# A change to a kernel

A Trainium2 kernel in raw Bass. Each change is traced through the code before it is run; then its result is given, and at the end why.

## The inputs

From the reference program:

~~~python
D_MODEL = 1024
BATCH = 1
SEQ = 512
DEPTH = 1
DEC_BATCH = 1
DEC_SEQ = 2048
PAST_LEN = 128
D_PLE = 256
RW_HEADS = 8
RW_HEAD_DIM = 64
RW_WIDTH = RW_HEADS * RW_HEAD_DIM
W_LORA = 64
A_LORA = 64
RW_CONV_COLS = 3 * RW_WIDTH + 2 * W_LORA + A_LORA
DA_HEADS = 4
DA_QK_DIM = 64
DA_V_DIM = 2 * DA_QK_DIM
DA_WIDTH = DA_HEADS * DA_V_DIM
MIX_WIDTH = RW_WIDTH + DA_WIDTH
IN_COLS = RW_CONV_COLS + RW_WIDTH + 4 * DA_WIDTH
CONV_WIDTH = 3
Q_BLOCK = 128
NORM_EPS = 1e-6
LN_X_EPS = 64e-5
KK_EPS = 1e-12
ALIBI_MAX_BIAS = 8.0
kernel_name = 'hybrid_rwkv7_diffattn_encoder'
_drawn_inputs = setup_inputs
def setup_inputs(seed: int = 0) -> dict:
    key = jax.random.key(seed)
    ks = jax.random.split(key, 32)
    f32 = jnp.float32
    def nrm(k, shape, s):
        return s * jax.random.normal(k, shape, f32)
    return {
        'x_prompt': nrm(ks[0], (BATCH, SEQ, D_MODEL), 1.0),
        'x_sample': nrm(ks[1], (DEC_BATCH, DEC_SEQ, D_MODEL), 1.0),
        'p_prompt': nrm(ks[2], (DEPTH, BATCH, SEQ, D_PLE), 1.0),
        'p_sample': nrm(ks[3], (DEPTH, DEC_BATCH, DEC_SEQ, D_PLE), 1.0),
        'norm_pre': 1.0 + nrm(ks[4], (DEPTH, D_MODEL), 0.05),
        'w_in': nrm(ks[5], (DEPTH, D_MODEL, IN_COLS), D_MODEL ** -0.5),
        'w_out': nrm(ks[6], (DEPTH, MIX_WIDTH, D_MODEL), MIX_WIDTH ** -0.5),
        'rw_conv_w': jnp.array([0.25, 1.0, 0.25], f32)[None, :, None]
                     + nrm(ks[7], (DEPTH, CONV_WIDTH, RW_CONV_COLS), 0.05),
        'rw_conv_b': nrm(ks[8], (DEPTH, RW_CONV_COLS), 0.01),
        'rw_w0': nrm(ks[9], (DEPTH, 2, RW_WIDTH), 1.0) - 0.5,
        'rw_w_up': nrm(ks[10], (DEPTH, 2, W_LORA, RW_WIDTH), 0.5 * W_LORA ** -0.5),
        'rw_a0': nrm(ks[11], (DEPTH, RW_WIDTH), 0.1),
        'rw_a_up': nrm(ks[12], (DEPTH, A_LORA, RW_WIDTH), 0.5 * A_LORA ** -0.5),
        'rw_k_k': 0.85 + nrm(ks[13], (DEPTH, RW_WIDTH), 0.05),
        'rw_k_a': 1.0 + nrm(ks[14], (DEPTH, RW_WIDTH), 0.05),
        'rw_r_k': nrm(ks[15], (DEPTH, RW_HEADS, RW_HEAD_DIM), 0.1),
        'rw_ln_g': 1.0 + nrm(ks[16], (DEPTH, RW_WIDTH), 0.05),
        'rw_ln_b': nrm(ks[17], (DEPTH, RW_WIDTH), 0.01),
        'da_q_norm': 1.0 + nrm(ks[18], (DEPTH, 2, DA_QK_DIM), 0.05),
        'da_k_norm': 1.0 + nrm(ks[19], (DEPTH, 2, DA_QK_DIM), 0.05),
        'da_lambda': nrm(ks[20], (DEPTH, 4, DA_QK_DIM), 0.1),
        'da_subln': 1.0 + nrm(ks[21], (DEPTH, DA_V_DIM), 0.05),
        'ple_proj': nrm(ks[22], (DEPTH, D_PLE, D_MODEL), D_PLE ** -0.5),
        'ple_norm': 1.0 + nrm(ks[23], (DEPTH, D_MODEL), 0.05),
        'ple_gate_w': nrm(ks[24], (DEPTH, D_MODEL, D_MODEL), D_MODEL ** -0.5),
        'ple_gate_b': nrm(ks[25], (DEPTH, D_MODEL), 0.01),
    }
def setup_inputs(seed=0):
    import zlib
    import numpy as np
    out = dict(_drawn_inputs(seed))
    spreads = {}
    factors = {'rw_conv_b': 8.0,
     'rw_a0': 3.01,
     'rw_k_k': 43.654,
     'rw_ln_g': 3.323,
     'rw_ln_b': 35.426,
     'da_q_norm': 4.342,
     'da_k_norm': 4.274,
     'da_subln': 4.184,
     'ple_norm': 2.705,
     'ple_gate_b': 35.044}
    for name, (base, spread) in spreads.items():
        noise = np.random.default_rng([zlib.crc32(name.encode()), seed]).standard_normal(out[name].shape)
        drawn = base * np.exp(spread * noise) if base else spread * noise
        out[name] = __import__('jax').numpy.asarray(drawn.astype(out[name].dtype))
    for name, factor in factors.items():
        out[name] = (out[name] * factor).astype(out[name].dtype)
    return out
~~~

## The kernel

This version passes the check below. Parts that the changes do not touch are left out, as marked.

~~~python
import concourse.bass as bass
from concourse import mybir
from contextlib import ExitStack
F32 = mybir.dt.float32
ALU = mybir.AluOpType
ACT = mybir.ActivationFunctionType
AX = mybir.AxisListType
D_MODEL = 1024
D_PLE = 256
RW_HEADS, RW_DIM = 8, 64
RW_WIDTH = RW_HEADS * RW_DIM
LORA = 64
CONV_COLS = 3 * RW_WIDTH + 3 * LORA
DA_HEADS, DA_DIM = 4, 64
DA_WIDTH = DA_HEADS * 2 * DA_DIM
IN_COLS = CONV_COLS + RW_WIDTH + 4 * DA_WIDTH
P = 128
# ... lines 18 to 21 left out
SLOPES = [2.0 ** (-8.0 * (h + 1) / DA_HEADS) for h in range(DA_HEADS)]
class Phase:
# ... lines 24 to 32 left out
    def sb(self, name, shape):
        return self.ctx.enter_context(self.nc.sbuf_tensor(f"{self.name}_{name}", shape, F32))
    def banks(self, name, n):
        return [self.ctx.enter_context(self.nc.psum_tensor(f"{self.name}_{name}{i}", [P, 512], F32)) for i in range(n)]
# ... lines 37 to 41 left out
        self.eng, self.sem, self.base, self.n = eng, sem, base, 0
# ... lines 43 to 47 left out
def project_phase(nc, tokens, x_blocks, norm_pre, w_in, q_gain, k_gain, ident_d, conv_in, q_kT, v_tok, gates):
    BT = 256
    NB = tokens // BT
    NM = (CONV_COLS + P - 1) // P
    LAST = CONV_COLS - (NM - 1) * P
    with Phase(nc, "pj") as ph:
# ... lines 54 to 62 left out
        ident = ph.sb("ident", [P, P])
# ... lines 64 to 112 left out
                sp.sem_inc(s["passed"], 1)
# ... lines 114 to 120 left out
        def _(act):
            act.sem_inc(s["cm_evac"], 2)
            act.sem_inc(s["tm_act"], 4)
            act.sem_inc(s["conv_stored"], 32)
            act.sem_inc(s["tok_stored"], 48)
            def x_stats(n, first=False):
# ... lines 127 to 130 left out
                for t in range(2):
                    if t:
                        act.wait_ge(s["x_squared"], n * 2 + 1)
                    nc.scalar.activation(junk[:, :], x[:, t, :], ACT.Square, accum_out=xs[:, t, 0:1]).then_inc(s["x_squared"], 1)
                act.wait_ge(s["x_mean"], n + 1)
                nc.scalar.activation(xs[:, :, 1], xs[:, :, 0], ACT.Sqrt).then_inc(s["x_root"], 1)
            def body(b, par, more):
                if more:
                    x_stats(b + 1)
                for m in range(NM):
                    rows = LAST if m == NM - 1 else P
# ... lines 142 to 144 left out
                    nc.scalar.copy(conv_out[0:rows, m, :], cm[m % 2][0:rows, 0:BT]).then_inc(s["cm_evac"], 1)
                for t in range(2):
                    for g in range(5):
# ... lines 148 to 150 left out
                        if g < 2:
                            if g == 0:
                                act.wait_ge(s["tr_ready"], b * 8 + 4 + (0 if t == 0 else (6 if more else 2)))
                            nc.scalar.copy(qk[:, g * 512:g * 512 + 512], src).then_inc(s["tm_act"], 1)
                            if g == 1:
                                act.wait_ge(s["tm_act"], b * 10 + n + 5)
                                act.wait_ge(s["x_squared"], b * 2 + (4 if more else 2))
# ... lines 158 to 165 left out
                        else:
                            nc.scalar.activation(tok_out[:, g - 2, t, :], src, ACT.Tanh, scale=0.5).then_inc(s["tm_act"], 1)
# ... lines 168 to 170 left out
        def _(dve):
            dve.sem_inc(s["tr_evac"], 2)
            dve.sem_inc(s["tm_dve"], 4)
            dve.sem_inc(s["x_step"], 2)
            dve.sem_inc(s["qk_step"], 2)
            dve.sem_inc(s["qk_stored"], 32)
# ... lines 177 to 182 left out
            def x_norm(n):
                dve.wait_ge(s["x_squared"], n * 2 + 2)
                nc.vector.tensor_scalar(xs[:, :, 0], xs[:, :, 0], 1.0 / D_MODEL, NORM_EPS, ALU.mult, ALU.add).then_inc(s["x_mean"], 1)
# ... lines 186 to 191 left out
                dve.sem_inc(s["x_step"], 1)
            def x_evac(n, par, base):
                for t in range(2):
                    for hf in range(2):
                        dve.wait_ge(s["tr_ready"], base + 2 * t + hf + 1)
# ... lines 197 to 200 left out
            def body(b, par, more):
# ... lines 202 to 205 left out
                def qk_norm(t):
                    dve.wait_ge(s["qk_squared"], b * 2 + t + 1)
                    nc.vector.tensor_reduce(qs[:, 0, :], junk[:, :].rearrange("p (g d) -> p g d", d=DA_DIM), AX.X, ALU.add).then_inc(s["qk_step"], 1)
                    dve.wait_ge(s["qk_step"], b * 2 + t + 3)
                    nc.vector.tensor_scalar(qs[:, 0, :], qs[:, 0, :], 1.0 / DA_DIM, NORM_EPS, ALU.mult, ALU.add).then_inc(s["qk_mean"], 1)
# ... lines 211 to 224 left out
                def gate(t):
                    for g in (3, 4):
                        n = 5 * t + g
                        dve.wait_ge(s["tm_act"], b * 10 + n + 5)
                        nc.vector.scalar_tensor_tensor(tok_out[:, g - 2, t, :], tok_out[:, g - 2, t, :], 1.0,
                                                       tm[(10 * par + n) % 4][:, :], ALU.add, ALU.mult).then_inc(s["tm_dve"], 1)
# ... lines 231 to 237 left out
            dve.wait_ge(s["const"], 32)
# ... lines 239 to 241 left out
        def _(pe):
            pe.wait_ge(s["const"], 32)
            def x_transpose(n, base):
                for t in range(2):
                    pe.wait_ge(s["xn_ready"], n * 2 + t + 1)
                    for hf in range(2):
                        pe.wait_ge(s["tr_evac"], base + 2 * t + hf + 1)
# ... lines 249 to 252 left out
            def body(b, par, more):
# ... lines 254 to 256 left out
                for m in range(NM):
                    rows = LAST if m == NM - 1 else P
# ... lines 259 to 295 left out
def vector_table(nc, rows, psum, eng_dma, sem, conv_w, conv_b, w0, a0, k_k, k_a, r_k):
# ... lines 297 to 307 left out
    for at, v in ((T_A0, a0[0]), (T_KK, k_k[0]), (T_KA, k_a[0])):
# ... lines 309 to 311 left out
def prepare_phase(nc, tokens, conv_in, packs, w_up, a_up, ident_d, vectors, table):
    BT = 512
    NB = tokens // BT
    NQ = BT // P
    G = RW_WIDTH // P
    with Phase(nc, "pr") as ph:
        rows = ph.sb("rows", [T_END, P])
# ... lines 319 to 321 left out
        ident = ph.sb("ident", [P, P])
        pair = ph.sb("pair", [P, 2])
        halo = ph.sb("halo", [P, NB, 2])
        zero = ph.sb("zero", [P, 14])
# ... lines 326 to 350 left out
        def _(sp):
            sp.dma_start(ident[:, :], ident_d).then_inc(s["const"], 16)
# ... lines 353 to 355 left out
            sp.dma_start(wup[:, :], w_up[0].rearrange("d r c -> (d r) c")).then_inc(s["const"], 16)
            sp.dma_start(aup[:, :], a_up[0]).then_inc(s["const"], 16)
            pads = conv_in.rearrange("(m p) t -> p m t", p=P)
            for c in (0, tokens + 1):
                sp.dma_start(pads[:, :, c], zero[:, :], allow_slow_non_contiguous=True).then_inc(s["pads"], 16)
# ... lines 361 to 373 left out
            for i in range(2):
                sp.wait_ge(s[f"stored{i}"], NB * 32 + 16)
        @block.gpsimd
        def _(pool):
            nc.gpsimd.memset(rows[:, :], 0.0).then_inc(s["rows0"], 1)
            nc.gpsimd.memset(zero[:, :], 0.0).then_inc(s["rows0"], 1)
# ... lines 380 to 391 left out
        def _(act):
            act.sem_inc(s["tz"], 1)
            act.wait_ge(s["step"], 6)
            def first(g, b, par, slot, src, dst, m):
                rws = LORA if m == 13 else P
                return nc.scalar.activation(dst[0:rws, slot, :], src[0:rws, slot, 1:BT + 1], ACT.Identity,
                                            bias=table[0:rws, T_BIAS + m:T_BIAS + m + 1],
                                            scale=table[0:rws, T_CONV + 14 + m:T_CONV + 14 + m + 1])
            with act.Fori(0, NB) as b:
# ... lines 401 to 409 left out
                def finish(g):
# ... lines 411 to 414 left out
                    for d in range(2):
                        nc.scalar.activation(th[i][:, d, :], lg[i][d][:, :], ACT.Tanh, scale=0.5,
                                             bias=half[:, 4 * d + g:4 * d + g + 1]).then_inc(s["th_ready"], 1)
                    nc.scalar.activation(th[i][:, 2, :], lg[i][2][:, :], ACT.Tanh, scale=0.5,
                                         bias=half[:, 8 + g:9 + g]).then_inc(s["th_ready"], 1)
                    act.wait_ge(s["conv_done"], b * 4 + g + 3)
                    nc.scalar.activation(sq[i][:, :], cc[i][:, 1, :], ACT.Square, scale=nkk[:, g:g + 1]).then_inc(s["sq_ready"], 1)
# ... lines 422 to 431 left out
        def _(pe):
            pe.sem_inc(s["lg_ready"], 2)
            pe.wait_ge(s["const"], 3 * 16)
            pe.wait_ge(s["tab"], 13 * 16)
            pe.wait_ge(s["setup"], 11)
            nc.tensor.transpose(trb[:, 0:T_END], rows[:, :], ident[0:T_END, 0:T_END]).then_inc(s["tr_ready"], 1)
# ... lines 438 to 457 left out
        def _(dve):
            for n, c in (("zconv", 2), ("conv_done", 2), ("th_ready", 6), ("var_ready", 1), ("packed", 2), ("stored0", 16), ("stored1", 16)):
                dve.sem_inc(s[n], c)
# ... lines 461 to 466 left out
            nc.vector.tensor_scalar(ka2[:, 1, :], table[:, T_KA:T_KA + 4], -0.5, 1.0, ALU.mult, ALU.add).then_inc(s["step"], 1)
            dve.wait_ge(s["step"], 5)
            dve.wait_ge(s["setup"], 11)
            dve.sem_inc(s["step"], 1)
            PER = 84
            with dve.Fori(0, NB) as b:
# ... lines 473 to 512 left out
                def finish(g):
# ... lines 514 to 520 left out
                    nc.vector.tensor_scalar(st8[:, 0, :], ssb[:, 0:8], KK_EPS, None, ALU.add).then_inc(s["var_ready"], 1)
# ... lines 522 to 549 left out
def unit_phase(nc, tokens, packs, carry, local, ident_d, table):
# ... lines 551 to 553 left out
    with Phase(nc, "un") as ph:
        ident = ph.sb("ident", [P, P])
# ... lines 556 to 560 left out
        nm = ph.sb("nm", [P, 2])
# ... lines 562 to 582 left out
        tb = ph.banks("tb", 2)
        sc = ph.banks("sc", 2)
# ... lines 585 to 598 left out
        def _(sp):
            sp.dma_start(ident[:, :], ident_d).then_inc(s["const"], 16)
            for h in range(2):
                sp.dma_start(ident2[64 * h:64 * h + 64, :], ident_d[0:64, 0:64]).then_inc(s["const"], 16)
# ... lines 603 to 620 left out
        def _(pool):
# ... lines 622 to 639 left out
            pool.wait_ge(s["const"], 48)
# ... lines 641 to 673 left out
        def _(act):
            act.sem_inc(s["tr_evac"], 1)
            def exps(n, j, par):
                act.wait_ge(s[f"pk{par}"], j * 16 + 16)
                act.wait_ge(s["prep_done"], n * 2 + 1)
                nc.scalar.mul(nm[:, :], pk[par][:, 64:64 + P + 2:P + 1], -1.0).then_inc(s["exp_ready"], 1)
                act.wait_ge(s["exp_ready"], n * 6 + 1)
                for d in range(2):
                    F = pk[par][:, 129 * d:129 * d + 129]
                    nc.scalar.activation(up[:, d, :], F, ACT.Exp, bias=nm[:, d:d + 1]).then_inc(s["exp_ready"], 1)
                    nc.scalar.activation(down[:, d, :], F, ACT.Exp, scale=-1.0, bias=pk[par][:, 129 * d + 64:129 * d + 65]).then_inc(s["exp_ready"], 1)
                nc.scalar.activation(mid[:, :], nm[:, :], ACT.Exp, scale=-1.0).then_inc(s["exp_ready"], 1)
# ... lines 686 to 703 left out
        def _(dve):
            for n, c in (("s_evac", 2), ("out_evac", 3), ("y_evac", 1), ("prep_done", 1), ("carry0", 16), ("carry1", 16), ("local0", 16), ("local1", 16)):
                dve.sem_inc(s[n], c)
            dve.wait_ge(s["setup"], 15)
            dve.wait_ge(s["const"], 48)
# ... lines 709 to 712 left out
            def body(n, j, par, more):
                for d in range(2):
                    for h in range(2):
                        u = 2 * d + h
                        dve.wait_ge(s["s_ready"], n * 4 + u + 1)
                        nc.vector.tensor_tensor(sm[d][:, h, :, :], sc[h][:, :].rearrange("p (k t) -> p k t", k=4), mask[:, d, :, :], ALU.mult).then_inc(s["s_evac"], 1)
                    dve.wait_ge(s["s_evac"], n * 4 + 2 * d + 4)
                    nc.vector.tensor_tensor(tt_[d][1][:, :, :], sm[d][:, :, 0, :], ident[:, :].unsqueeze(1).broadcast_to([P, 2, P]), ALU.add).then_inc(s["tt_evac"], 1)
                for h in range(2):
                    nc.vector.tensor_tensor(a1[h][:, :, :], tb[h][:, 256:512].rearrange("p (d t) -> p d t", d=2),
                                            mask[:, ::-1, 0, :], ALU.mult).then_inc(s["a_evac"], 1)
                for d in range(2):
                    dve.wait_ge(s["x_ready"], n * 2 + d + 1)
                    nc.vector.tensor_copy(ax[:, 2 * d:2 * d + 2, 64:128], tb[d][:, 0:128].rearrange("p (h c) -> p h c", h=2)).then_inc(s["x_evac"], 1)
                for k in range(2, 8):
                    for d in range(2):
                        dve.wait_ge(s["tt_ready"], n * 12 + 2 * (k - 2) + d + 1)
                        dve.wait_ge(s["tt_evac"], n * 14 + 2 * (k - 2) + d + 1)
                        nc.vector.tensor_tensor(tt_[d][k % 2][:, :, :], tt_[d][(k - 1) % 2][:, :, :],
                                                tb[d][:, 0:256].rearrange("p (h t) -> p h t", h=2), ALU.add).then_inc(s["tt_evac"], 1)
# ... lines 733 to 735 left out
                nc.vector.tensor_tensor(carry_out[par][:, :, :], ob[:, :].rearrange("p (d c) -> p d c", d=2), ad[par][:, :, :], ALU.add).then_inc(s["out_evac"], 1)
                dve.wait_ge(s[f"local{par}"], j * 16 + 16)
                dve.wait_ge(s["y_ready"], n + 1)
                nc.vector.tensor_copy(local_out[par][:, 0:2, :].rearrange("p d c -> p (d c)"), sc[0][:, 0:256]).then_inc(s["y_evac"], 1)
                for h in range(2):
                    nc.vector.tensor_scalar(local_out[par][:, 2, 64 * h:64 * h + 64], v_tok[:, 64 * h:64 * h + 64], sc[1][:, h:h + 1], None, ALU.mult).then_inc(s["y_evac"], 1)
            chunks(dve, body)
        @block.tensor
        def _(pe):
            pe.wait_ge(s["const"], 48)
            pe.wait_ge(s["rk_ready"], 1)
            mm = nc.tensor.matmul
            def body(n, j, par, more):
# ... lines 749 to 751 left out
                for u in range(4):
                    d, h = u // 2, u % 2
                    hs = slice(64 * h, 64 * h + 64)
                    pe.wait_ge(s["s_evac"], n * 4 + u + 1)
                    rhs = A[hs, d, :, :].rearrange("p k t -> p (k t)")
                    mm(sc[h][:, 0:256], B[hs, d, 0, :], rhs, start=True, stop=True)
                    mm(sc[h][:, 256:512], B[hs, d, 1, :], rhs, start=True, stop=True)
                    mm(tb[h][:, 256 + P * d:384 + P * d], A[hs, d, 0, :], B[hs, d, 0, :], start=True, stop=True).then_inc(s["s_ready"], 1)
                pe.wait_ge(s["prep_done"], n * 2 + 3)
                pe.wait_ge(s["tr_evac"], n * 3 + 1)
                for k, src in enumerate((pk[par][:, PK_V:PK_V + P], aa[par][:, 0, :], aa[par][:, 1, :])):
                    last = nc.tensor.transpose(tr[:, k * P:(k + 1) * P], src, ident[:, :])
                last.then_inc(s["tr_ready"], 1)
                for d in range(2):
# ... lines 766 to 771 left out
                    if d == 0:
                        pe.wait_ge(s["tr_evac"], n * 3 + 3)
                        for k in range(4):
                            last = nc.tensor.transpose(tr[:, k * P:(k + 1) * P], bh[par][:, k // 2, k % 2, :], ident[:, :])
                        last.then_inc(s["tr_ready"], 1)
                    for h in range(2):
                        last = mm(tb[d][:, 64 * h:64 * h + 64], sm[d][:, h, 2, :], v_tok[:, 64 * h:64 * h + 64], start=True, stop=True)
                    last.then_inc(s["x_ready"], 1)
                for k in range(2, 8):
                    for d in range(2):
# ... lines 782 to 792 left out
                        for h in range(2):
                            last = mm(tb[d][:, P * h:P * h + P], w[:, h, 0, :], t[:, h, :], start=True, stop=True)
                        last.then_inc(s["tt_ready"], 1)
                mm(sc[1][:, 0:2], rkk[par][:, :], rk[:, bass.ds(n, 1), :].rearrange("p a c -> p (a c)"), start=True, stop=True)
# ... lines 797 to 802 left out
                for u in range(4):
                    d, h = u // 2, u % 2
                    hs = slice(64 * h, 64 * h + 64)
                    W, Z = wz[d][:, h, 0:64], wz[d][:, h, 64:128]
                    o = ob[hs, 256 * d:256 * d + 256]
                    pe.wait_ge(s["wz_evac"], n * 2 + d + 1)
                    mm(o[:, 0:64], W, bh_tok[:, d, 0, hs], start=True, stop=True)
                    mm(o[:, 64:192], W, sm[d][:, h, 1, :], start=True, stop=True)
# ... lines 811 to 814 left out
                for u in range(4):
                    d, h = u // 2, u % 2
                    hs = slice(64 * h, 64 * h + 64)
                    mm(sc[0][:, 64 * u:64 * u + 64], sm[d][:, h, 1, :], wz[d][:, h, 64:128], start=True, stop=False)
                    last = mm(sc[0][:, 64 * u:64 * u + 64], sm[d][:, h, 3, :], v_tok[:, hs], start=False, stop=True)
                last.then_inc(s["y_ready"], 1)
            chunks(pe, body)
def chain_phase(nc, tokens, sequences, carry, local, y):
    G = RW_WIDTH // P
    NCH = tokens // P
    with Phase(nc, "ch") as ph:
# ... lines 826 to 831 left out
        s = {n: ph.sem(n) for n in ("loaded0", "loaded1", "h_ready", "h_evac", "y_ready", "y_evac", "stored0", "stored1", "passed")}
# ... lines 833 to 862 left out
        def _(dve):
            dve.sem_inc(s["y_evac"], 5)
            for par in range(2):
                dve.sem_inc(s[f"stored{par}"], 32)
# ... lines 867 to 870 left out
            def body(t, chunk, par, half, i):
                dve.wait_ge(s["h_ready"], t + 1)
                nc.vector.tensor_tensor(H[1 - par][:, :, :], hb[par][:, :].rearrange("p (u c) -> p u c", c=64),
                                        cb[par][:, :, :, 192:256].rearrange("p d g c -> p (d g) c"), ALU.add).then_inc(s["h_evac"], 1)
                dve.wait_ge(s["stored%d" % par], half * 32 + 32)
                dve.wait_ge(s["y_ready"], t + 1)
                for d in range(2):
                    for h in range(2):
                        nc.vector.tensor_tensor(yo[par][:, d, :, 64 * h:64 * h + 64], yb[2 * d + h][:, 0:256].rearrange("p (g c) -> p g c", c=64),
                                                lb[par][:, d, :, 64 * h:64 * h + 64], ALU.add).then_inc(s["y_evac"], 1)
            steps(dve, body, start)
        @block.tensor
        def _(pe):
            def body(t, chunk, par, half, i):
                pe.wait_ge(s[f"loaded{par}"], half * 64 + 64)
                pe.wait_ge(s["h_evac"], t + i + 1)
                pe.sem_inc(s["passed"], 1)
                units = [(d, g, h) for h in range(2) for d in range(2) for g in range(G)]
                for d, g, h in units:
                    hs = slice(64 * h, 64 * h + 64)
                    u = G * d + g
                    last = nc.tensor.matmul(hb[par][hs, 64 * u:64 * u + 64], cb[par][hs, d, g, 0:64], H[par][hs, u, :], start=True, stop=True)
                last.then_inc(s["h_ready"], 1)
                pe.wait_ge(s["y_evac"], t * 4 + 5)
                for d, g, h in units:
                    hs = slice(64 * h, 64 * h + 64)
                    last = nc.tensor.matmul(yb[2 * d + h][:, 64 * g:64 * g + 64], cb[par][hs, d, g, 64:192], H[par][hs, G * d + g, :], start=True, stop=True)
                last.then_inc(s["y_ready"], 1)
            steps(pe, body)
def attention_phase(nc, name, first, count, q_kT, v_tok, o_tok, lam_d, ident_d):
    S = count * P
    NB = S // 512
    W = min(S, 1024)
    NG = S // W
    GP = 2 * NG
    t0 = first * P
    HD = DA_HEADS
# ... lines 908 to 917 stand in the diff
        nm = ph.sb("nm", [P, 2, 2])
        rs = ph.sb("rs", [P, 2, 2])
        ri = ph.sb("ri", [P, 2, 2])
        cf = ph.sb("cf", [P, 2])
        ident = ph.sb("ident", [P, P])
        lv = ph.sb("lv", [P, 4, DA_DIM])
        lp = ph.sb("lp", [P, 2, DA_DIM])
        ls = ph.sb("ls", [P, 4])
        nlam = ph.sb("nlam", [P, 1])
        gb = [ph.ctx.enter_context(nc.psum_tensor(f"{name}_g{i}", [P, W], F32)) for i in range(2)]
# ... lines 928 to 940 stand in the diff
                    body(j * 2, j, 0, True)
                    body(j * 2 + 1, j, 1, True)
            body(count - 2, count // 2 - 1, 0, True)
            body(count - 1, count // 2 - 1, 1, False)
        @block.sync
        def _(sp):
# ... lines 947 to 955 stand in the diff
            load_q(1, 1)
            def body(n, j, par, more):
                if more and not (isinstance(n, int) and n + 2 >= count):
                    sp.wait_ge(s["sc_ready"], n * (4 * GP) + 4 * GP)
                    load_q(n + 2, par)
                sp.wait_ge(s["pv_evac"], n * 4 + 6)
                sp.dma_start(o_v[n], o[par][:, :]).then_inc(s[f"stored{par}"], 16)
            tiles(sp, body)
            for par in range(2):
# ... lines 965 to 972 stand in the diff
        def _(act):
            act.sem_inc(s["tp_evac"], 2)
            act.sem_inc(s["pv_evac"], 2)
            for i in range(2):
                act.sem_inc(s[f"stored{i}"], 16)
            act.wait_ge(s["lam"], 3)
# ... lines 979 to 1010 stand in the diff
            dve.sem_inc(s["red"], 2)
            dve.wait_ge(s["const"], 32)
            nc.vector.tensor_tensor(lp[:, :, :], lv[:, 0:4:2, :], lv[:, 1:4:2, :], ALU.mult).then_inc(s["lam"], 1)
            dve.wait_ge(s["lam"], 1)
            nc.vector.tensor_reduce(ls[:, 0:2], lp[:, :, :], AX.X, ALU.add).then_inc(s["lam"], 1)
            dve.wait_ge(s["wide0"], 1)
            nc.vector.scalar_tensor_tensor(wide[:, :], wide[:, :], -1.0, wide[:, :], ALU.mult, ALU.min).then_inc(s["wide1"], 1)
            dve.wait_ge(s["lam"], 2)
            dve.sem_inc(s["lam"], 1)
            dve.wait_ge(s["lam_exp"], 1)
            nc.vector.tensor_tensor(nlam[:, :], ls[:, 3:4], ls[:, 2:3], ALU.subtract).then_inc(s["lam"], 1)
# ... lines 1022 to 1041 stand in the diff
                nc.vector.reciprocal(ri[:, i, :], rs[:, i, :]).then_inc(s["att_step"], 1)
# ... lines 1043 to 1095 stand in the diff
    NT = tokens // P
    HALF = D_MODEL // 2
    ln_g_d, ln_b_d, subln_d, ple_norm_d, gate_b_d = rows
    with Phase(nc, "fn") as ph:
        wo = ph.sb("wo", [P, KC, D_MODEL])
        wg = ph.sb("wg", [P, KC, D_MODEL])
        wp = ph.sb("wp", [P, 2, D_MODEL])
        ident = ph.sb("ident", [P, P])
        ln_g, ln_b, subln = ph.sb("ln_g", [P, 512]), ph.sb("ln_b", [P, 512]), ph.sb("subln", [P, 512])
        ple_norm, gate_b = ph.sb("ple_norm", [P, D_MODEL]), ph.sb("gate_b", [P, D_MODEL])
        x = [ph.sb(f"x{i}", [P, D_MODEL]) for i in range(2)]
        p = [ph.sb(f"p{i}", [P, D_PLE]) for i in range(2)]
        yb = [ph.sb(f"yb{i}", [P, 2, 512]) for i in range(2)]
        bonus = [ph.sb(f"bonus{i}", [P, G, P]) for i in range(2)]
        gt = [ph.sb(f"gt{i}", [P, 2, 512]) for i in range(2)]
        o = [ph.sb(f"o{i}", [P, 512]) for i in range(2)]
        yy = ph.sb("yy", [P, 512])
        junk = ph.sb("junk", [P, 2, 512])
        st12 = ph.sb("st12", [P, 4, 12])
        mix = ph.sb("mix", [P, D_MODEL])
        mixT, hT, pT = ph.sb("mixT", [P, KC, P]), ph.sb("hT", [P, KC, P]), ph.sb("pT", [P, 2, P])
        h = ph.sb("h", [P, D_MODEL])
        es = ph.sb("es", [P, 5])
        ejunk = ph.sb("ejunk", [P, 512])
# ... lines 1120 to 1125 left out
        gb = ph.banks("gb", 2)
        s = {n: ph.sem(n) for n in (
            "ident", "wo", "wp", "wg", "rows", "scaled", "in0", "in1", "centred", "sq_done", "var", "root", "mixed", "tr_ready", "tr_evac", "h_mm", "h_ready",
# ... lines 1129 to 1142 left out
        def _(sp):
# ... lines 1144 to 1148 left out
            sp.dma_start(ident[:, :], ident_d).then_inc(s["ident"], 16)
            sp.dma_start(subln[:, 0:P], subln_d.broadcast_to([P, P])).then_inc(s["rows"], 16)
            for dst, src, n in ((ln_g, ln_g_d, 512), (ln_b, ln_b_d, 512), (ple_norm, ple_norm_d, D_MODEL), (gate_b, gate_b_d, D_MODEL)):
                sp.dma_start(dst[:, :], src.broadcast_to([P, n])).then_inc(s["rows"], 16)
# ... lines 1153 to 1156 left out
            def body(n, j, par, more):
                if more and not (isinstance(n, int) and n + 2 >= NT):
# ... lines 1159 to 1167 left out
        def _(act):
            act.sem_inc(s["tr_evac"], 1)
# ... lines 1170 to 1180 left out
            def body(n, j, par, more):
# ... lines 1182 to 1186 left out
                for i in range(2):
                    if i:
                        act.wait_ge(s["e_sq"], n * 2 + 1)
                    nc.scalar.activation(ejunk[:, :], eb[i][:, :], ACT.Square, accum_out=es[:, i:i + 1]).then_inc(s["e_sq"], 1)
# ... lines 1191 to 1194 left out
                if more:
                    mix_stats(n + 1, j + par, 1 - par)
                act.wait_ge(s["z_ready"], n + 2)
                nc.scalar.activation(zz[:, :], zz[:, :], ACT.Tanh, scale=0.5).then_inc(s["th_ready"], 1)
# ... lines 1199 to 1201 left out
        def _(dve):
            for n, c in (("mixed", 1), ("en_done", 1), ("z_ready", 1), ("h_ready", 0), ("stored0", 16), ("stored1", 16)):
                if c:
                    dve.sem_inc(s[n], c)
            dve.wait_ge(s["rows"], 5 * 16)
# ... lines 1207 to 1215 left out
            def mixing(n, j, par):
# ... lines 1217 to 1223 left out
                then(tt(yy[:, :], yb[par][:, 0, :], yb[par][:, 1, :], ALU.add))
                then(nc.vector.tensor_reduce(st12[:, 0, 0:8], per_head(yy[:, :], 8), AX.X, ALU.add))
# ... lines 1226 to 1228 left out
                st.step(nc.vector.tensor_reduce(st12[:, 0, 8:12], per_head(junk[:, 1, :], 4), AX.X, ALU.add))
                dve.wait_ge(s["sq_done"], n * 2 + 2)
                then(nc.vector.tensor_reduce(st12[:, 0, 0:8], per_head(junk[:, 0, :], 8), AX.X, ALU.add))
                st.step(ts(st12[:, 1, 0:8], st12[:, 0, 0:8], 1.0 / 64, LN_EPS, ALU.mult, ALU.add))
                ts(st12[:, 1, 8:12], st12[:, 0, 8:12], 1.0 / P, NORM_EPS, ALU.mult, ALU.add).then_inc(s["var"], 1)
# ... lines 1234 to 1239 left out
                st.step(tt(yy[:, :], yy[:, :], ln_b[:, :], ALU.add))
                then(tt(mix[:, 512:1024], o[par][:, :], gt[par][:, 1, :], ALU.mult))
                then(tt(yy[:, :], yy[:, :], bonus[par][:, :, :].rearrange("p g c -> p (g c)"), ALU.add))
                nc.vector.scalar_tensor_tensor(mix[:, 0:512], yy[:, :], 0.5, gt[par][:, 0, :], ALU.mult, ALU.mult).then_inc(s["mixed"], 1)
                return st
            def body(n, j, par, more):
                for i in range(2):
                    dve.wait_ge(s["h_mm"], n * 2 + i + 1)
                    c = slice(i * HALF, (i + 1) * HALF)
                    nc.vector.tensor_tensor(h[:, c], hb[i][:, :], x[par][:, c], ALU.add).then_inc(s["h_ready"], 1)
                dve.wait_ge(s["e_sq"], n * 2 + 2)
                nc.vector.tensor_scalar(es[:, 2:3], es[:, 0:1], es[:, 1:2], 1.0 / D_MODEL, ALU.add, ALU.mult).then_inc(s["tail"], 1)
                dve.wait_ge(s["tail"], n * 5 + 1)
                nc.vector.tensor_scalar(es[:, 2:3], es[:, 2:3], NORM_EPS, None, ALU.add).then_inc(s["e_var"], 1)
# ... lines 1254 to 1256 left out
                for i in range(2):
                    c = slice(i * HALF, (i + 1) * HALF)
                    ins = nc.vector.scalar_tensor_tensor(en[:, c], eb[i][:, :], es[:, 4:5], ple_norm[:, c], ALU.mult, ALU.mult)
                    ins.then_inc(s["en_done" if i else "tail"], 1)
                if more:
                    mixing(n + 1, j + par, 1 - par)
                for i in range(2):
                    dve.wait_ge(s["g_mm"], n * 2 + i + 1)
                    c = slice(i * HALF, (i + 1) * HALF)
                    ins = nc.vector.tensor_tensor(zz[:, c], gb[i][:, :], gate_b[:, c], ALU.add)
# ... lines 1267 to 1269 left out
                nc.vector.scalar_tensor_tensor(zz[:, :], zz[:, :], 1.0, en[:, :], ALU.add, ALU.mult).then_inc(s["tail"], 1)
                dve.wait_ge(s[f"stored{par}"], j * 16 + 16)
                dve.wait_ge(s["tail"], n * 5 + 5)
                nc.vector.scalar_tensor_tensor(out[par][:, :], zz[:, :], 0.5, h[:, :], ALU.mult, ALU.add).then_inc(s["out_ready"], 1)
# ... lines 1274 to 1278 left out
        def _(pe):
            pe.wait_ge(s["ident"], 16)
            def transposes(n, i, bank, before, sources):
                pe.wait_ge(s["tr_evac"], n * 5 + before + 1)
                for k, src in enumerate(sources):
                    last = nc.tensor.transpose(tr[bank][:, k * P:(k + 1) * P], src, ident[:, :])
# ... lines 1285 to 1291 left out
            def body(n, j, par, more):
                cols = [slice(k * P, (k + 1) * P) for k in range(KC)]
# ... lines 1294 to 1317 left out
def hybrid_encoder(nc, a, out, sequences):
# ... lines 1319 to 1324 left out
    q_kT = scratch("q_kT", (2 * DA_WIDTH, tokens))
# ... lines 1326 to 1332 left out
    with ExitStack() as ctx:
        table = ctx.enter_context(nc.sbuf_tensor("table", [P, T_END], F32))
# ... lines 1335 to 1363 left out
~~~

## The check

Each version is built for the chip and then run in the instruction-level simulator with its race detector on. The run must end, and the outputs must be finite and agree with the reference within bounds. A version can fail by a data race, a semaphore race, a deadlock, NaN or inf, wrong values, a read of memory that it has not written, or a refusal by the build. The simulator fills memory that was never written with NaN and refuses most reads of bytes that still belong to an earlier tile. The race detector takes semaphore waits and drains, with what follows from them, as order. Queue order serves between TensorE's matmuls and transposes, except in the row-tile case below; on another engine it does not order a compute instruction's write after an earlier compute instruction's read, whatever the distance. It also counts as data races, when nothing orders them, two engines on one PSUM bank and 32-partition quadrant, reads included; two matmuls from different row tiles of one tiling mode into one bank and quadrant; and two Pool instructions in which different Q7 cores both read or both write the same 16 partitions, the cores being counted from each operand's start partition. A wait on an engine's compute instruction covers its earlier compute instructions. Most reads of SBUF or PSUM bytes last written under another tensor's name are refused, padding included.

## Change 1, to the kernel above

~~~diff
--- before.py
+++ after.py
@@ -908,10 +908,11 @@
     with Phase(nc, name) as ph:
         kT = ph.sb("kT", [P, HD, S])
         v = ph.sb("v", [P, count, DA_WIDTH])
-        qz = [ph.sb(f"qz{i}", [P, HD, 2, P]) for i in range(2)]
+        qz = [ph.sb(f"qz{i}", [P, HD, P]) for i in range(2)]
         wide = ph.sb("wide", [P, 2 * S - P])
         nd = [ph.sb(f"nd{i}", [P, S]) for i in range(2)]
-        sc = [[ph.sb(f"sc{i}{m}", [P, S]) for m in range(2)] for i in range(2)]
+        sc0 = [ph.sb(f"sca{i}", [P, S]) for i in range(4)]
+        sc1 = [ph.sb(f"scb{i}", [P, S]) for i in range(2)]
         attT = [ph.sb(f"attT{i}", [P, count, P]) for i in range(2)]
         o = [ph.sb(f"o{i}", [P, DA_WIDTH]) for i in range(2)]
         mx = ph.sb("mx", [P, 2, 2, 2])
@@ -928,13 +929,19 @@
         tb = ph.banks("tb", 2)
         pb = ph.banks("pb", 2)
         s = {n: ph.sem(n) for n in (
-            "const", "kv", "lam", "lam_exp", "wide0", "wide1", "zero", "q0", "q1", "sc_ready", "red", "nm_ready", "exp_done", "att_step", "att_done",
+            "const", "kv", "lam", "lam_exp", "wide0", "wide1", "q0", "q1", "sc_ready", "red", "nm_ready", "exp_done", "att_step", "att_done",
             "tp_ready", "tp_evac", "pv_ready", "pv_evac", "nd_ready", "stored0", "stored1", "passed")}
         block = ph.ctx.enter_context(nc.Block())
-        q_v = q_kT[0:DA_WIDTH, t0:t0 + S].rearrange("(h m d) (c t) -> c m d h t", h=HD, m=2, t=P)
+        q_v = q_kT[0:DA_WIDTH, t0:t0 + S].rearrange("(h r) (c t) -> c r h t", r=P, t=P)
         k_v = q_kT[DA_WIDTH:2 * DA_WIDTH, t0:t0 + S].rearrange("(h r) t -> r h t", r=P)
         v_v = v_tok[t0:t0 + S].rearrange("(c p) n -> p c n", p=P)
         o_v = o_tok[t0:t0 + S].rearrange("(c p) n -> c p n", p=P)
+        def scores_of(h, m):
+            return sc0[h] if m == 0 else sc1[h % 2]
+        def ahead(n, j, par, h, more, d):
+            if h + d < HD:
+                return n, j, par, h + d
+            return (n + 1, j + par, 1 - par, h + d - HD) if more else None
         def tiles(eng, body):
             if count > 2:
                 with eng.Fori(0, count // 2 - 1) as j:
@@ -947,9 +954,7 @@
             sp.dma_start(ident[:, :], ident_d).then_inc(s["const"], 16)
             sp.dma_start(lv[:, :, :].rearrange("p a d -> p (a d)"), lam_d.rearrange("o a d -> o (a d)").broadcast_to([P, 4 * DA_DIM])).then_inc(s["const"], 16)
             def load_q(n, par):
-                for m in range(2):
-                    sp.dma_start(qz[par][64 * m:64 * m + 64, :, m, :], q_v[n][m]).then_inc(s[f"q{par}"], 16)
-            sp.wait_ge(s["zero"], 2)
+                sp.dma_start(qz[par][:, :, :], q_v[n]).then_inc(s[f"q{par}"], 16)
             load_q(0, 0)
             sp.dma_start(kT[:, :, :], k_v).then_inc(s["kv"], 16)
             sp.dma_start(v[:, :, :], v_v).then_inc(s["kv"], 16)
@@ -965,8 +970,6 @@
                 sp.wait_ge(s[f"stored{par}"], count * 8 + 16)
         @block.gpsimd
         def _(pool):
-            for i in range(2):
-                nc.gpsimd.memset(qz[i][:, :, :, :], 0.0).then_inc(s["zero"], 1)
             nc.gpsimd.iota(wide[:, :], pattern=[[-1, 2 * S - P]], base=S - P, channel_multiplier=1,
                            allow_small_or_imprecise_dtypes=True).then_inc(s["wide0"], 1)
         @block.scalar
@@ -979,32 +982,33 @@
             nc.scalar.activation(ls[:, 2:4], ls[:, 0:2], ACT.Exp).then_inc(s["lam_exp"], 1)
             def distances(n, par):
                 nc.scalar.copy(nd[par][:, :], wide[:, bass.ds(n * -P + (count - 1) * P, S)]).then_inc(s["nd_ready"], 1)
-            def exp(n, h, m):
+            def exp(n, j, par, h, m):
                 act.wait_ge(s["nm_ready"], n * 8 + 2 * h + m + 1)
-                nc.scalar.activation(sc[h % 2][m][:, :], sc[h % 2][m][:, :], ACT.Exp, bias=nm[:, h % 2, m:m + 1],
+                t = scores_of(h, m)
+                nc.scalar.activation(t[:, :], t[:, :], ACT.Exp, bias=nm[:, h % 2, m:m + 1],
                                      accum_out=rs[:, h % 2, m:m + 1]).then_inc(s["exp_done"], 1)
             act.wait_ge(s["wide1"], 1)
             distances(0, 0)
-            exp(0, 0, 0)
-            exp(0, 0, 1)
+            exp(0, 0, 0, 0, 0)
+            exp(0, 0, 0, 0, 1)
+            exp(0, 0, 0, 1, 0)
             def body(n, j, par, more):
                 for h in range(HD):
-                    nxt = (n, h + 1) if h + 1 < HD else ((n + 1, 0) if more else None)
-                    if nxt:
-                        exp(*nxt, 0)
+                    if h == 0 and more:
+                        distances(n + 1, 1 - par)
                     act.wait_ge(s["pv_ready"], n * 4 + h + 1)
                     for k in range(NB):
-                        i = NB * h + k
-                        act.wait_ge(s["tp_ready"], n * (4 * NB) + i + 2 + NB)
+                        act.wait_ge(s["tp_ready"], n * (4 * NB) + NB * h + k + 1 + 4 * NB)
                         nc.scalar.copy(attT[h % 2][:, 4 * k:4 * k + 4, :].rearrange("p c q -> p (c q)"), tb[(k if NB > 1 else h) % 2][:, :]).then_inc(s["tp_evac"], 1)
-                    if nxt:
-                        exp(*nxt, 1)
+                    one, two = ahead(n, j, par, h, more, 1), ahead(n, j, par, h, more, 2)
+                    if one:
+                        exp(*one, 1)
+                    if two:
+                        exp(*two, 0)
                     act.wait_ge(s["pv_ready"], n * 4 + h + 3)
                     if h == 0:
                         act.wait_ge(s[f"stored{par}"], j * 16 + 16)
                     nc.scalar.activation(o[par][:, h * P:(h + 1) * P], pb[h % 2][:, 0:P], ACT.Copy, scale=ri[:, h % 2, 0:1]).then_inc(s["pv_evac"], 1)
-                    if h == 1 and more:
-                        distances(n + 1, 1 - par)
             tiles(act, body)
         @block.vector
         def _(dve):
@@ -1022,20 +1026,23 @@
             dve.wait_ge(s["lam"], 4)
             nc.vector.tensor_scalar(nlam[:, :], nlam[:, :], -LAM_INIT, None, ALU.add).then_inc(s["lam"], 1)
             dve.wait_ge(s["lam"], 5)
-            def reduce(n, par, h, m):
+            def reduce(n, j, par, h, again=True):
                 i = h % 2
-                if m == 0:
-                    dve.wait_ge(s["nd_ready"], n + 1)
-                    dve.wait_ge(s["tp_ready"], n * (4 * NB) + NB * h + 1)
+                if again:
+                    dve.wait_ge(s["att_done"], n * 4 + h - 1)
+                dve.wait_ge(s["nd_ready"], n + 1)
+                dve.wait_ge(s["tp_ready"], n * (4 * NB) + NB * h + NB)
+                base = n * (4 * GP) + GP * h
                 for k in range(NG):
-                    g = m * NG + k
-                    dve.wait_ge(s["sc_ready"], n * (4 * GP) + GP * h + g + 1)
-                    dve.sem_inc(s["passed"], 1)
-                    nc.vector.tensor_tensor_reduce(out=sc[i][m][:, k * W:(k + 1) * W], in0=gb[g % 2][:, :], in1=nd[par][:, k * W:(k + 1) * W],
-                                                   scale=SLOPES[h], scalar=-3e38, op0=ALU.add, op1=ALU.max,
-                                                   accum_out=mx[:, i, m, k:k + 1]).then_inc(s["red"], 1)
-                dve.wait_ge(s["red"], n * (4 * GP) + GP * h + (m + 1) * NG + 2)
-                nc.vector.tensor_scalar(nm[:, i, m:m + 1], mx[:, i, m, 0:1], mx[:, i, m, NG - 1:NG], -1.0, ALU.max, ALU.mult).then_inc(s["nm_ready"], 1)
+                    for m in range(2):
+                        dve.wait_ge(s["sc_ready"], base + 2 * k + m + 1)
+                        dve.sem_inc(s["passed"], 1)
+                        nc.vector.tensor_tensor_reduce(out=scores_of(h, m)[:, k * W:(k + 1) * W], in0=gb[m][:, :], in1=nd[par][:, k * W:(k + 1) * W],
+                                                       scale=SLOPES[h], scalar=-3e38, op0=ALU.add, op1=ALU.max,
+                                                       accum_out=mx[:, i, m, k:k + 1]).then_inc(s["red"], 1)
+                for m in range(2):
+                    dve.wait_ge(s["red"], base + 2 * (NG - 1) + m + 1 + 2)
+                    nc.vector.tensor_scalar(nm[:, i, m:m + 1], mx[:, i, m, 0:1], mx[:, i, m, NG - 1:NG], -1.0, ALU.max, ALU.mult).then_inc(s["nm_ready"], 1)
             def combine(n, h):
                 i = h % 2
                 dve.wait_ge(s["exp_done"], n * 8 + 2 * h + 2)
@@ -1043,53 +1050,57 @@
                 dve.wait_ge(s["att_step"], n * 8 + 2 * h + 1)
                 nc.vector.scalar_tensor_tensor(cf[:, i:i + 1], rs[:, i, 0:1], ri[:, i, 1:2], nlam[:, :], ALU.mult, ALU.mult).then_inc(s["att_step"], 1)
                 dve.wait_ge(s["att_step"], n * 8 + 2 * h + 2)
-                nc.vector.scalar_tensor_tensor(sc[i][0][:, :], sc[i][1][:, :], cf[:, i:i + 1], sc[i][0][:, :], ALU.mult, ALU.add).then_inc(s["att_done"], 1)
-            reduce(0, 0, 0, 0)
-            reduce(0, 0, 0, 1)
+                nc.vector.scalar_tensor_tensor(sc0[h][:, :], sc1[i][:, :], cf[:, i:i + 1], sc0[h][:, :], ALU.mult, ALU.add).then_inc(s["att_done"], 1)
+            reduce(0, 0, 0, 0, False)
+            reduce(0, 0, 0, 1, False)
             def body(n, j, par, more):
                 for h in range(HD):
-                    nxt = (n, par, h + 1) if h + 1 < HD else ((n + 1, 1 - par, 0) if more else None)
-                    if nxt:
-                        reduce(*nxt, 0)
                     combine(n, h)
-                    if nxt:
-                        reduce(*nxt, 1)
+                    two = ahead(n, j, par, h, more, 2)
+                    if two:
+                        reduce(*two)
             tiles(dve, body)
         @block.tensor
         def _(pe):
-            pe.sem_inc(s["tp_ready"], NB + 1)
+            pe.sem_inc(s["tp_ready"], 4 * NB)
             pe.sem_inc(s["pv_ready"], 2)
             pe.wait_ge(s["const"], 32)
             pe.wait_ge(s["kv"], 32)
-            def scores(n, j, par, h):
-                if h == 0:
-                    pe.wait_ge(s[f"q{par}"], j * 32 + 32)
-                for m in range(2):
-                    for k in range(NG):
-                        g = m * NG + k
-                        pe.wait_ge(s["red"], n * (4 * GP) + GP * h + g + 1)
-                        for c in range(W // 512):
-                            at = k * W + c * 512
-                            last = nc.tensor.matmul(gb[g % 2][:, c * 512:(c + 1) * 512], qz[par][:, h, m, :], kT[:, h, at:at + 512], start=True, stop=True)
-                        last.then_inc(s["sc_ready"], 1)
-            scores(0, 0, 0, 0)
+            def scores(n, j, par, h, ks):
+                base = n * (4 * GP) + GP * h
+                if h == 0 and 0 in ks:
+                    pe.wait_ge(s[f"q{par}"], j * 16 + 16)
+                for k in ks:
+                    for c in range(W // 512):
+                        at = k * W + c * 512
+                        for m in range(2):
+                            rows = slice(64 * m, 64 * m + 64)
+                            if c == 0:
+                                pe.wait_ge(s["red"], base + 2 * k + m + 1)
+                            last = nc.tensor.matmul(gb[m][:, c * 512:(c + 1) * 512], qz[par][rows, h, :], kT[rows, h, at:at + 512], start=True, stop=True)
+                            if c == W // 512 - 1:
+                                last.then_inc(s["sc_ready"], 1)
+            scores(0, 0, 0, 0, range(NG))
+            scores(0, 0, 0, 1, range(NG))
+            scores(0, 0, 0, 2, [0])
             def body(n, j, par, more):
                 for h in range(HD):
-                    if h + 1 < HD:
-                        scores(n, j, par, h + 1)
-                    elif more:
-                        scores(n + 1, j + par, 1 - par, 0)
+                    two, three = ahead(n, j, par, h, more, 2), ahead(n, j, par, h, more, 3)
                     pe.wait_ge(s["att_done"], n * 4 + h + 1)
                     for k in range(NB):
                         pe.wait_ge(s["tp_evac"], n * (4 * NB) + NB * h + k + 1)
                         for c in range(4):
-                            last = nc.tensor.transpose(tb[(k if NB > 1 else h) % 2][:, c * P:(c + 1) * P], sc[h % 2][0][:, (4 * k + c) * P:(4 * k + c + 1) * P], ident[:, :])
+                            last = nc.tensor.transpose(tb[(k if NB > 1 else h) % 2][:, c * P:(c + 1) * P], sc0[h][:, (4 * k + c) * P:(4 * k + c + 1) * P], ident[:, :])
                         last.then_inc(s["tp_ready"], 1)
+                    if two and NG > 1:
+                        scores(*two, range(1, NG))
                     pe.wait_ge(s["tp_evac"], n * (4 * NB) + NB * h + NB + 2)
                     pe.wait_ge(s["pv_evac"], n * 4 + h + 1)
                     for c in range(count):
                         last = nc.tensor.matmul(pb[h % 2][:, 0:P], attT[h % 2][:, c, :], v[:, c, h * P:(h + 1) * P], start=(c == 0), stop=(c == count - 1))
                     last.then_inc(s["pv_ready"], 1)
+                    if three:
+                        scores(*three, [0])
             tiles(pe, body)
 def output_phase(nc, tokens, x_t, p_t, y, local, gates, o_tok, out_t, w_out, ple_proj, gate_w, rows, ident_d):
     G = RW_WIDTH // P
~~~

### Trace

1. Hunks in order.
 - `qz` becomes `[P, HD, P]`. The 2x2 `sc` buffers become `sc0` (four) and `sc1` (two).
 - Semaphore `zero` goes, `q_v` is re-viewed, and `scores_of` and `ahead` are added.
 - `load_q` is one DMA and its wait on `zero` goes. The Pool memsets of `qz` go.
 - ACT: `exp` runs further ahead, `distances` moves to h == 0, and the `tp_ready` offset becomes 4*NB.
 - DVE: `reduce` covers both maps, two heads ahead, with a new `att_done` wait.
 - PE: scores use 64-row slices, `gb[m]` replaces `gb[g % 2]`, and the initial `tp_ready` increment is 4*NB.

2. Shapes. For S=2048: count=16, NB=4, W=1024, NG=2, GP=4. For S=512: count=4, NB=1, W=512, NG=1, GP=2.
 SBUF per partition at S=2048: kT 32768, v 32768, qz 4096, wide 15872, nd 16384, sc0+sc1 49152, attT 16384, o 4096. That is 171520 bytes, plus about 2.5 KiB of small tiles and `table`. The Trainium skill's SBUF page gives about 208 KiB usable, so it fits. PSUM is unchanged: `gb` 4 banks, `tb` 2, `pb` 2.

3. Query layout. Old rows were `(h m d)`; the new view is `(h r)` with r = 64m+d, giving `q_v[n]` as [128, 4, 128], which matches `qz[par][:, :, :]`. `k_v` uses the same r. So `qz[rows, h, :]` against `kT[rows, h, ...]` contracts exactly the 64 rows of map m, where the zero halves previously removed the other map. The DMA writes every byte of `qz`, so the memset has no remaining reader. One DMA gives 16: tile 0 waits 16, and tile 2 (j=1) waits 32. From n=1, `ahead` gives j+par = 1 and parity 0, hence 32, as needed.

4. Do the row tiles collide in PSUM? Rows 0-63 always write `gb[0]` and rows 64-127 always write `gb[1]`, which are distinct banks at both W. Transposes and value products use all 128 rows, in `tb` and `pb`. No bank is shared between row tiles.
 Could `sc_ready` come in a different order from the two row tiles? The Trainium skill's TensorE page states that matmuls start and end in program order, concurrent tiles included. `unit_phase` also counts `s_ready` across alternating `hs` halves. The waits therefore name the right producers.

5. Score order on PE. Prologue: head 0, head 1, head 2 [k=0]. Body h=0: head 2 [k=1], then head 3 [0]. Body h=1: head 3 [1], then tile n+1 head 0 [0]. Body h=3: head 1 [1], head 2 [0] of n+1. With NG=1 the middle call is skipped. Order is always (n, h, k, m), one increment per (k, m), so GP per head.
 PE waits `red >= base+2k+m+1` with 2 initial: group index g needs g-1 reductions, so index g-2 is finished, the last user of `gb[m]`. DVE's reductions run in the same (k, m) order. `load_q(n+2)` waits 4*GP more counts, so all scores of tile n are complete, both row tiles included.

6. `reduce` at S=2048, head 0: the `red` waits for `nm` are 2+0+1+2 = 5 for m=0 (3 reductions, k=1,m=0 included) and 6 for m=1. Both cover their `mx` columns.
 WAR on `mx`, `sc1` and `cf`, where DVE order alone does not serve: reduce(h') waits `att_done >= 4n+h'-1`, so combine(h'-2) is complete, along with everything earlier on DVE. For n=1, h'=0 the value is 3, that is combine of head 2 in tile 0, same parity. The first two reduces use i=0 and i=1 and need no such wait.

7. `sc0[h']` was last read by the transposes of four heads earlier. DVE waits `tp_ready >= 4NB*n + NB*h' + NB`, with 4*NB initial. At n=1, h'=0, NB=4: 20-16 = 4 transposes groups, all of tile 0 head 0. This is exact. For the prologue, 4 and 8 are met by the initial 16.
 ACT's wait at n=0, h=0, k=0 is 17, the first real transpose group. The old form, i+2+NB with NB+1 initial, named the same group.

8. ACT order: exp (0,0), (0,1), (1,0); body h then issues (h+1,1), (h+2,0). `exp_done` therefore counts in 2h+m order, and combine's `n*8+2h+2` is right.
 `rs[h%2, 0]` is rewritten by exp(h+2,0) after `nm_ready` of head h+2, issued on DVE after combine(h). `nm` is rewritten by reduce(h+2) after combine(h), which waited for both exps of h. `ri` is rewritten by combine(h+2), after exp(h+2,1) in ACT body h+1, which follows the `o` activation of h. All three are ordered.

9. `distances(n+1, 1-par)` at h == 0 overwrites the `nd` last read by reduce(n-1, head 3). Before it, ACT has passed exp(n,1,0), whose `nm_ready` comes from reduce(n,1), later on DVE. The WAR closes. Its consumer, reduce(n+1,0), runs in DVE body h=2 and waits `nd_ready >= n+2`.

10. Deadlock? NG=2, body h=0. ACT must evacuate head 0's transposes, then run exp(1,1) and exp(2,0). exp(2,0) needs reduce(2), which needs head 2 k=1 scores. PE issues those after head 0's transposes, whose evacuation precedes exp(2,0) on ACT. Scores k=1 need reduction k=0, whose scores came in the prologue. PE's value product then needs only the evacuations and `pv_evac`, and head 3 [0] needs head 2's reductions, which DVE can finish.
 NG=1: head 3 [0] needs reduce(2), whose scores were in the prologue. At h=1, PE's scores of n+1 need `qz`, loaded by SP in body n-1 after all scores of tile n-1. For the last tile `ahead` returns None where heads run out, and all prior heads were already scheduled. No cycle appears.

11. `tb`, `attT`, `pb`: PE's `tp_evac` and `pv_evac` waits and ACT's `pv_ready` waits keep their constants and relative orders. The new interleaved scores touch none of these buffers.

12. The riskiest new access is reduce's write two heads ahead into `sc0`, `sc1` and `mx`. It is closed by the `tp_ready` wait with 4*NB initial and by `att_done` at n*4+h-1. Row-tile writes are closed by the fixed `gb[m]` split. No fault was found; the forecast is that the version passes.

Verdict before the run: it passes the check (chance of passing: 88 in 100).

### Result

The version passed the check. It also gave the right result on a Trainium2 chip.

## Why change 1 passed

A near version failed with a data race:

~~~text
RaceCondition: Single-core race (core 0)
WRITE(at0_scb0) without proper synchronization with prior op READ(at0_scb0) which is DVE instruction #2985, but this WRITE is only synchronized with DVE instructions through #2984.
[cut]
~~~

From that version to this one:

~~~diff
--- before.py
+++ after.py
@@ -1027,6 +1027,8 @@
             nc.vector.tensor_scalar(nlam[:, :], nlam[:, :], -LAM_INIT, None, ALU.add).then_inc(s["lam"], 1)
             dve.wait_ge(s["lam"], 5)
-            def reduce(n, j, par, h):
+            def reduce(n, j, par, h, again=True):
                 i = h % 2
+                if again:
+                    dve.wait_ge(s["att_done"], n * 4 + h - 1)
                 dve.wait_ge(s["nd_ready"], n + 1)
                 dve.wait_ge(s["tp_ready"], n * (4 * NB) + NB * h + NB)
@@ -1050,6 +1052,6 @@
                 dve.wait_ge(s["att_step"], n * 8 + 2 * h + 2)
                 nc.vector.scalar_tensor_tensor(sc0[h][:, :], sc1[i][:, :], cf[:, i:i + 1], sc0[h][:, :], ALU.mult, ALU.add).then_inc(s["att_done"], 1)
-            reduce(0, 0, 0, 0)
-            reduce(0, 0, 0, 1)
+            reduce(0, 0, 0, 0, False)
+            reduce(0, 0, 0, 1, False)
             def body(n, j, par, more):
                 for h in range(HD):
~~~

The easiest place to break was the reuse of `sc1`, which holds two tiles for four heads. `combine(n, h)` ends by reading `sc1[i]` in the instruction that increments `att_done`. The DVE body then calls `reduce(*two)`, which writes `scores_of(h, 1)`, the same `sc1[h % 2]`, two heads later.

The check's statement decides the case: outside TensorE, queue order does not order a compute instruction's write after an earlier compute instruction's read. The line that supplies the order is `dve.wait_ge(s["att_done"], n * 4 + h - 1)`. For head 2 of tile 0 it waits for 1, which is combine of head 0. For head 0 of tile 1 it waits for 3, which is combine of head 2.

The near version lacked that line. Its message names a write to `at0_scb0`, which is `sc1[0]`, against a read by DVE #2985, with order only through #2984. The pair is the `combine` read, the only DVE read of `sc1`, and the next `reduce` write. The `att_step` wait covers the `cf` instruction, which fits #2984, and DVE had no wait on the one after. The other waits before the first `sc1` write of `reduce` (`nd_ready`, `tp_ready`, and `sc_ready` for k = 0) do not cover that combine. The `False` argument exempts the two prologue calls, which have no earlier reader.

The trace in hindsight. The forecast was right. Step 6 decided it: it names `sc1`, says DVE order alone does not serve, and closes the hazard with `att_done >= 4n+h'-1`, recounted as 3 for head 0 of tile 1. The near version's message confirms that hazard. The recount agrees on 171520 bytes, on `red` waits of 5 and 6, on 20-16 = 4 transpose groups, and on 17 for ACT's first `tp_ready` wait. The pass settles steps 4 and 10: the split of `gb[m]` by row tile raised no bank conflict, and the run-ahead order on ACT, DVE and PE ended without a deadlock.

To carry over. When a change moves a producer earlier on the same Vector queue into a rotating buffer, look for a semaphore wait on the last reader of that slot, and count it for the first reuse and across the tile boundary; issue order after the read does not count in this check.
